# A change to a kernel

A Trainium2 kernel in raw Bass. Each change is traced through the code before it is run; then its result is given, and at the end why.

## The inputs

From the reference program:

~~~python
D_MODEL = 1024
BATCH = 1
SEQ = 256
DEPTH = 1
POOL_WIDTH = D_MODEL // 2
POOL_WINDOWS = (2, 4, 8, 16)
POOL_GROUPS = len(POOL_WINDOWS)
POOL_GC = POOL_WIDTH // POOL_GROUPS
HEAD_DIM = 64
ATTN_HEADS = (D_MODEL // 2) // HEAD_DIM
ATTN_WIDTH = ATTN_HEADS * HEAD_DIM
MOBA_BLOCK = 256
MOBA_TOPK = 3
QUERY_CHUNK = 64
ROPE_THETA = 500000.0
ROT_DIM = HEAD_DIM // 4
N_BRANCH = 2
IN_WIDTH = 2 * POOL_WIDTH + 4 * ATTN_WIDTH + N_BRANCH * D_MODEL
EPS = 1e-6
DEPTH_2 = 2
CHUNK = 64
Q_BLOCK = 128
N_HEADS_SB = 8
N_HEADS_DIFF = 4
N_HEADS_CHUNK = D_MODEL // HEAD_DIM
D_SB = N_HEADS_SB * HEAD_DIM
D_DIFF = N_HEADS_DIFF * 2 * HEAD_DIM
D_MIX = D_SB + D_DIFF
D_IN_EVEN = 3 * D_SB + 3 * D_DIFF
ROT_DIM_2 = HEAD_DIM // 4
LEFT_CHUNKS = 8
BAND = (LEFT_CHUNKS + 1) * CHUNK
REL_CLIP = 128
N_REL = 2 * REL_CLIP + 1
D_FF_DENSE = 2816
N_EXPERTS = 8
TOP_K = 2
D_FF_EXPERT = 3584
RMS_EPS = 1e-6
N_EVEN = (DEPTH_2 + 1) // 2
N_ODD = DEPTH_2 // 2
F32 = jnp.float32
DEPTH_3 = 2
def setup_inputs(seed=0):
    out = dict(first_inputs(seed))
    for name, value in second_inputs(seed + 1).items():
        if name != "x":
            out[name + "_2"] = value
    for name, value in third_inputs(seed + 2).items():
        if name != "x":
            out[name + "_3"] = value
    return out
def setup_inputs(seed=0):
    import zlib
    import numpy as np
    out = dict(_drawn_inputs(seed))
    spreads = {}
    factors = {'b_ada': 2.69,
     'ev_q_norm_2': 3.016,
     'od_attn_norm_2': 2.671,
     'od_q_norm_2': 3.609,
     'od_k_norm_2': 3.009,
     'nsa_pe_k_3': 64.0,
     'nsa_pe_v_3': 4.875,
     'norm_g_3': 3.029,
     'nsa_w_ck1_3': 4.294,
     'nsa_w_ck2_3': 4.076}
    for name, (base, spread) in spreads.items():
        noise = np.random.default_rng([zlib.crc32(name.encode()), seed]).standard_normal(out[name].shape)
        drawn = base * np.exp(spread * noise) if base else spread * noise
        out[name] = jnp.asarray(drawn.astype(out[name].dtype))
    for name, factor in factors.items():
        out[name] = (out[name] * factor).astype(out[name].dtype)
    return out
~~~

## The kernel

This version passes the check below. Parts that the changes do not touch are left out, as marked.

~~~python
from contextlib import ExitStack
import numpy as np
import concourse.bass as bass
from concourse import mybir
F32 = mybir.dt.float32
F32R = mybir.dt.float32r
BF16 = mybir.dt.bfloat16
I32 = mybir.dt.int32
ALU = mybir.AluOpType
ACT = mybir.ActivationFunctionType
AX = mybir.AxisListType
S = 256
TT = S // 128
D = 1024
KD = D // 128
# ... lines 16 to 25 left out
MOE_CHUNKS = 6 * CF
GATHER_AT = (12, 19, 26, 33)
TILE_MAX = 11
NCMP = 15
CPAD = 32
# ... lines 31 to 83 left out
def build(nc, t):
    ctx = ExitStack()
    with ctx:
        def sb(name, shape, dt=F32):
            return ctx.enter_context(nc.sbuf_tensor(name, shape, dt))
        def sem(name):
            return ctx.enter_context(nc.semaphore(name))
        X = sb("X", [128, TT, D])
        XTH = sb("XTH", [128, KD, S], F32R)
        XTL = sb("XTL", [128, KD, S], F32R)
# ... lines 94 to 98 left out
        O = sb("O", [128, TT, D])
# ... lines 100 to 102 left out
        ident = sb("ident", [128, 128])
# ... lines 104 to 111 left out
        scr = sb("scr", [128, 1920])
# ... lines 113 to 116 left out
        stat = sb("stat", [128, 64])
# ... lines 118 to 120 left out
        lam = sb("lam", [128, 4])
        posi = sb("posi", [128, TT], I32)
        bank = [ctx.enter_context(nc.psum_tensor(f"bank{b}", [128, 512], F32)) for b in range(8)]
        E = [scr[:, 384 * i:384 * i + 384] for i in range(3)]
        E_KEYS, E_COLS = KT[:, 4:6, :].rearrange("p a s -> p (a s)")[:, 0:384], P[:, 0, 512:896]
# ... lines 126 to 191 left out
        c_z4 = [cols(w["fox_w_in_3"], 3088 + 512 * i, 512) for i in range(2)]
# ... lines 193 to 210 left out
        c_z5 = [[half_cols(2608, 0)]]
# ... lines 212 to 229 left out
        consumed = sem("consumed")
# ... lines 231 to 252 left out
# ... lines 253 to 258 stand in the diff
        class Transposes:
            def __init__(self, items, split=False, banks=(4, 5, 6, 7)):
                self.banks = banks
                self.items, self.n, self.split = items, -(-len(items) // 2), split
                self.b, self.ba, self.bd = base["turn"], base["turn_act"], base["turn_dve"]
                self.na = self.n if split else (self.n + 1) // 2
                self.nd = self.n if split else self.n // 2
                base["turn"] += self.n
                base["turn_act"] += self.na
                base["turn_dve"] += self.nd
            def pe(self, pe, ready=lambda i: None, first=0, end=None):
                for i in range(first, self.n if end is None else end):
                    ready(i)
                    if i >= 4 and self.split:
                        pe.wait_ge(turn_dve, self.bd + i - 3)
                    elif i >= 4:
                        pe.wait_ge(turn_dve if i % 2 else turn_act, (self.bd if i % 2 else self.ba) + (i - 4) // 2 + 1)
                    for j, (src, _, _) in enumerate(self.items[2 * i:2 * i + 2]):
                        for tt in range(TT):
                            last = nc.tensor.transpose(self.at(i)[:, j * S + tt * 128:j * S + tt * 128 + 128],
                                                       src(tt), ident[:, :])
                    last.then_inc(turn_ready, 1)
            def act(self, act, first=0, end=None):
                for i in range(first, self.n if end is None else end, 1 if self.split else 2):
                    act.wait_ge(turn_ready, self.b + i + 1)
                    for j, (_, dest, scale) in enumerate(self.items[2 * i:2 * i + 2]):
                        last = nc.scalar.activation(dest[0] if self.split else dest, self.at(i)[:, j * S:j * S + S],
                                                    ACT.Copy, scale=1.0 if scale is None else scale)
                    last.then_inc(turn_act, 1)
# ... lines 288 to 311 left out
        class HeadTransposes:
            def __init__(self, queries, keys):
                self.groups = [(False, *q) for q in queries] + [(True, *k) for k in keys]
                self.n = len(self.groups)
                self.b, self.ba, self.bd = base["turn"], base["turn_act"], base["turn_dve"]
                self.na, self.nd = (self.n + 1) // 2, self.n // 2
                base["turn"] += self.n
                base["turn_act"] += self.na
                base["turn_dve"] += self.nd
            def pe(self, pe, first=0, end=None):
                for i in range(first, self.n if end is None else end):
                    key, srcs, _, _ = self.groups[i]
                    if i >= 4:
                        pe.wait_ge(turn_dve if i % 2 else turn_act, (self.bd if i % 2 else self.ba) + (i - 4) // 2 + 1)
                    for j, src in enumerate(srcs):
                        for tt in range(TT):
                            at_ = j * S + (1 - tt if key else tt) * 128
                            last = nc.tensor.transpose(bank[4 + i % 4][:, at_:at_ + 128], src(tt), ident[:, :])
                    last.then_inc(turn_ready, 1)
            def act(self, act, first=0, end=None):
                for i in range(first, self.n if end is None else end, 2):
                    key, _, dest, how = self.groups[i]
                    src = bank[4 + i % 4][:, :]
                    act.wait_ge(turn_ready, self.b + i + 1)
                    nc.scalar.activation(dest, src, ACT.Copy, scale=how).then_inc(turn_act, 1)
            def dve(self, dve, first=0, end=None):
                for i in range(first + 1, self.n if end is None else end, 2):
                    key, _, dest, how = self.groups[i]
                    src = bank[4 + i % 4][:, :]
                    dve.wait_ge(turn_ready, self.b + i + 1)
                    nc.vector.tensor_scalar(dest, src, how, None, ALU.mult).then_inc(turn_dve, 1)
# ... lines 343 to 348 left out
        def three(out, x, wt, k, start, stop, check=False):
            nc.tensor.matmul(out, x[0], wt[0][:, k, :], start=start, stop=False, skip_group_check=check)
# ... lines 351 to 358 stand in the diff
                steps = [(c, part) for part in range(2) for c in range(by_parts)]
                steps += [(c, part) for c in range(by_parts, len(self.jobs)) for part in range(len(self.jobs[c][0]))]
                for c, part in steps:
                    chunks, width, _, _ = self.jobs[c]
                    if part == 0 and c in beside:
                        beside[c]()
                    if part == 0 and c >= 2:
                        pe.wait_ge(proj_act, self.ba + c - 1)
                    n, k0, nk = chunks[part]
# ... lines 368 to 373 stand in the diff
                    for tt, k in order:
# ... lines 375 to 378 left out
# ... lines 379 to 390 stand in the diff
                                                    if self.scale is not None else 1.0)
                    last.then_inc(proj_act, 1)
                    if c in beside:
                        beside[c]()
            def dve(self, dve, beside={}, during={}):
                for c, (chunks, _, _, _) in enumerate(self.jobs):
                    split_until(dve, beyond(chunks[-1][0], SPLIT - 1))
                    if c in during:
                        during[c]()
                    if c in beside:
                        dve.wait_ge(proj_act, self.ba + c + 1)
                        beside[c]()
            def wait(self, eng):
                eng.wait_ge(proj_act, self.ba + len(self.jobs))
        class OutProduct:
            def __init__(self, chunks, lhs, outs=None, part_ps=None):
                self.chunks, self.lhs = chunks, lhs
                self.outs, self.part_ps = outs or (lambda half, tt: bank[2 * tt + half]), part_ps or out_ps
            def pe(self, pe, first=True, last_=True, operand=None, closes=False, between={}, late=None, other_tokens=None):
                total = self.chunks[-1][1] + self.chunks[-1][2]
                for n, k0, nk in self.chunks:
# ... lines 412 to 415 left out
                    wt = take(pe, n)
# ... lines 417 to 440 left out
            def __init__(self, units, dv, bias, finish, pe_mask=None, bias_ready=None, fourth=E_COLS, spare_ready=None):
                self.spare_ready = spare_ready
                self.units, self.dv, self.bias, self.finish = units, dv, bias, finish
                self.pe_mask, self.bias_ready = pe_mask, bias_ready
                self.E = E + [fourth]
                self.G = 512 // dv
                self.u, self.g = base["unit"], base["group"]
                base["unit"] += len(units)
                base["group"] += len(units) // self.G
# ... lines 450 to 501 left out
            def act(self, act):
                for i in range(len(self.units)):
                    g, uu = i // self.G, i % self.G
                    act.wait_ge(maxed, self.u + i + 1)
                    if uu == 0 and g >= 2:
                        act.wait_ge(grouped, self.g + g - 1)
                    for t0, (a, n) in enumerate(((0, 128), (128, 256))):
                        e = self.E[i % 4][:, a:a + n]
                        last = nc.scalar.activation(e, e, ACT.Exp, bias=nmax[:, i % 4, t0:t0 + 1], scale=-1.0,
                                                    accum_out=rs[:, g % 2, t0, uu:uu + 1])
                    last.then_inc(exped, 1)
# ... lines 513 to 564 left out
        def normed(gain, of=None):
            src = O if of is None else of
            return [(lambda tt, k=k: src[:, tt, k * 128:k * 128 + 128], xt_dest(k), gain and col(gain[0], gain[1] + k))
                    for k in range(KD)]
# ... lines 569 to 574 stand in the diff
        band_in, rel_in = sem("band_in"), sem("rel_in")
        ada_cols, ada_set, xn_set = sem("ada_cols"), sem("ada_set"), sem("xn_set")
        gate_ready, gate_ps, gate_set = sem("gate_ready"), sem("gate_ps"), sem("gate_set")
# ... lines 578 to 584 stand in the diff
        BAND = O_FLAT[:, 0:1536].rearrange("p (g n) -> p g n", g=4)
        GRP = O_FLAT[:, 1536:2048].rearrange("p (g n) -> p g n", g=4)
        C = vec[:, VEC_ROWS["c"][0]:VEC_ROWS["c"][0] + 8]
# ... lines 588 to 634 left out
        def values(c0, n):
# ... lines 636 to 642 stand in the diff
        TD2 = HeadTransposes(query_pairs(1536, 4, 4, -0.125), key_pairs(2048, 4, 4))
        st_z, st_ln, st_sp, st_r, st_w, st_v, st_done = (sem("st_" + x) for x in ("z", "ln", "sp", "r", "w", "v", "done"))
# ... lines 645 to 651 stand in the diff
            link(dve, nc.vector.tensor_scalar(odd, odd, lam[:, 0:1], None, ALU.mult))
# ... lines 653 to 669 left out
        def gate_bank(f, tt):
# ... lines 671 to 677 stand in the diff
        def rel_bias(i, t0):
# ... lines 679 to 682 left out
        A4 = Attention([(*head(h), values(2048 + 64 * h, 64)) for h in range(16)], 64, rel_bias,
# ... lines 684 to 691 stand in the diff
        m_silu, m_mul, m_T, m_Th, m_Tl = (sem("m_" + x) for x in ("silu", "mul", "T", "Th", "Tl"))
# ... lines 693 to 709 left out
        MM = pview(8).rearrange("p (t k) -> p t k", t=2)
# ... lines 711 to 732 left out
        rows = nc.dram_tensor("rows", ((TILE_MAX + 1) * 128, D), F32, kind="Internal").ap()
# ... lines 734 to 739 left out
        T6 = Transposes(normed(("norm3", 0), X), split=True)
        FX = O[:, :, 768:784]
        FA = O[:, :, 784:800]
# ... lines 743 to 749 stand in the diff
        def c_home(h0, j):
# ... lines 751 to 763 left out
        A6 = Attention([(*head(h), values(2048 + 64 * h, 64)) for h in range(16)], 64, c_bias,
# ... lines 765 to 775 stand in the diff
# ... lines 776 to 908 left out
        def square(act, tt, src, col0=0, to=1):
# ... lines 910 to 927 left out
        def add_to_x(dve, seam, last_part, T, before=lambda: None, beside=lambda: None, outs=lambda half, tt: bank[2 * tt + half]):
# ... lines 929 to 1239 left out
        def _(act):
# ... lines 1241 to 1277 left out
            for half_ in range(2):
                nc.scalar.activation(GATE[:, 512 * half_:512 * half_ + 512], bank[half_][:, :], ACT.Copy).then_inc(gate_set, 1)
# ... lines 1280 to 1294 left out
            def tables():
# ... lines 1296 to 1303 stand in the diff
                written[key] = counts["act"]
                ins.then_inc(act_chain, 1)
            def log_weights(heads):
# ... lines 1307 to 1313 left out
                st_write(("exp", heads[-1]), nc.scalar.activation(ST_E[heads[-1]], ST_E[heads[-1]], ACT.Exp, scale=-1.0))
                for i in heads:
# ... lines 1316 to 1322 stand in the diff
            log_weights(LAST_HEADS)
            for i in range(8):
                act.wait_ge(st_r, i + 1)
                nc.scalar.activation(ST_E[i], ST_BANK[i][:, 0:384], ACT.Exp).then_inc(st_w, 1)
# ... lines 1327 to 1364 left out
            nc.scalar.activation(RH, RW[:, :, :], ACT.Copy).then_inc(r_hi, 1)
# ... lines 1366 to 1374 left out
# ... lines 1375 to 1382 stand in the diff
            moe_tiles[act.engine] = tiles
            with act.Fori(0, tiles) as w:
                def hidden_hi(f):
                    act.wait_ge(m_T, w * CF + (f + 1))
                    nc.scalar.activation(MHT[f % 2][0], bank[4 + f % 2][:, :], ACT.Copy).then_inc(m_Th, 1)
                done = SPLIT
                for j, (f0, f1) in enumerate(pairs_):
# ... lines 1390 to 1392 left out
                    act.wait_ge(consumed, w * MOE_CHUNKS + (order_of(N0) + last_gate + 1))
                    if j:
                        act.wait_ge(m_mul, w * CF + f0)
                    for f in range(f0, f1):
                        nc.scalar.activation(MHID[:, f % 2, 0, :], bank[f % 2][:, :], ACT.Silu).then_inc(m_silu, 1)
# ... lines 1398 to 1406 left out
                act.wait_ge(consumed, w * MOE_CHUNKS + (order_of(N0) + MOE_CHUNKS))
                act.wait_ge(y_sent, 16 * w + 16)
                nc.scalar.activation(MY[:, 0:512], bank[6][:, :], ACT.Copy, scale=MG).then_inc(m_ya, 1)
# ... lines 1410 to 1414 left out
            def forget():
                act.wait_ge(f_in, 1)
# ... lines 1417 to 1423 stand in the diff
# ... lines 1424 to 1429 left out
            def block_hi(i, j):
# ... lines 1431 to 1433 left out
                nc.scalar.activation(XBH, block_tiles(i, j), ACT.Copy).then_inc(c_hi, 1)
            def hidden_act(i):
                used(act, c_ck1[2 * i + 1])
                nc.scalar.activation(CH[i], bank[4 + i][:, 0:256], ACT.Silu).then_inc(c_s, 1)
            def hidden_copy(i):
                act.wait_ge(c_hT, i + 1)
                nc.scalar.activation(CHT[i], bank[6 + i][:, 0:256], ACT.Copy).then_inc(c_hTh, 1)
            def weights_exp():
                for tt in range(TT):
                    act.wait_ge(q_m, tt + 1)
# ... lines 1444 to 1450 stand in the diff
# ... lines 1451 to 1464 left out
            nc.scalar.activation(X[:, 0, :], O[:, 0, :], ACT.Copy, scale=stat[:, 0:1]).then_inc(x_done, 1)
        @block.vector
        def _(dve):
# ... lines 1468 to 1481 left out
            for h in range(2):
# ... lines 1483 to 1494 left out
                for i in range(2 * h, 2 * h + 2):
# ... lines 1496 to 1501 left out
                    nc.vector.tensor_tensor(XTL[:, 2 * i:2 * i + 2, :], XT1[:, i // 2, i % 2 * 2:i % 2 * 2 + 2, :],
                                            XTH[:, 2 * i:2 * i + 2, :].bitcast(F32), ALU.subtract).then_inc(turn_dve, 1)
                if h == 0:
                    split_until(dve, c_in1[1][0][0] + 1)
            dve.wait_ge(gate_bias, 16)
# ... lines 1507 to 1513 stand in the diff
                    last = nc.vector.tensor_copy(scr[:, 256 * g:256 * g + 256],
# ... lines 1515 to 1585 left out
            for tt in range(TT):
                nc.vector.tensor_tensor(O[:, tt, :], X[:, tt, :], GAIN, ALU.mult).then_inc(y_half, 1)
# ... lines 1588 to 1598 left out
            def lambdas():
                dve.wait_ge(lam_in, 16)
                for k in range(2):
# ... lines 1602 to 1613 stand in the diff
            def rotate_heads():
# ... lines 1615 to 1621 stand in the diff
                    nc.vector.scalar_tensor_tensor(out=ST_E[i], in0=ST_BANK[i][:, 0:384], scalar=0.0, in1=ST_E[i],
# ... lines 1623 to 1673 left out
            add_product(dve, 2, DOWN[-1], T4)
# ... lines 1675 to 1681 stand in the diff
            nc.vector.tensor_tensor(RL, RW[:, :, :], RH.bitcast(F32), ALU.subtract).then_inc(r_lo, 1)
# ... lines 1683 to 1685 left out
            nc.vector.memset(stat[:, 60:61], 0.0).then_inc(p_free, 1)
# ... lines 1687 to 1709 left out
            dve.sem_inc(picked, 1)
            link(dve, nc.vector.tensor_scalar(OH1, RANK, 0.5, None, ALU.is_lt))
            dve.wait_ge(pos_ps, 1)
# ... lines 1713 to 1717 left out
            nc.vector.tensor_reduce(MM[:, :, 0], LG, AX.X, ALU.max)
# ... lines 1719 to 1725 stand in the diff
            nc.vector.tensor_reduce(XN_, OVER, AX.X, ALU.add)
# ... lines 1727 to 1738 left out
            nc.vector.tensor_copy(WORK[:, TILE_MAX:TILE_MAX + 1], XN_).then_inc(list_set, 1)
# ... lines 1740 to 1746 stand in the diff
            nc.vector.tensor_tensor(GW, OH1, spread(MM[:, :, 3]), ALU.mult)
            link(dve, nc.vector.tensor_tensor(TMP, OH2, spread(MM[:, :, 2]), ALU.mult))
# ... lines 1749 to 1751 left out
            dve.wait_ge(list_set, 1)
# ... lines 1753 to 1803 left out
            def forget():
                dve.wait_ge(f_ln, 1)
                nc.vector.scalar_tensor_tensor(out=FX, in0=FX, scalar=0.0, in1=FA, op0=ALU.min,
                                               op1=ALU.subtract).then_inc(f_log, 1)
# ... lines 1808 to 1821 left out
            def twice(pairs):
                for tt in range(TT):
                    for src, dest in pairs:
                        last = nc.vector.tensor_copy(dest(tt).rearrange("p (g a d) -> p g a d", g=4, a=2),
                                                     P[:, tt, src:src + 256].rearrange("p (g d) -> p g d", g=4)
                                                     .unsqueeze(2).to_broadcast([128, 4, 2, DH]))
                return last
# ... lines 1829 to 1831 left out
            def blocks(i, groups):
                dve.wait_ge(c_T, i + 1)
                for g in groups:
# ... lines 1835 to 1837 left out
                    for h in range(2):
                        rows = slice(64 * h, 64 * h + 64)
                        for j in range(2):
                            dest = block_tiles(i, j)[rows, :, g * CPAD:g * CPAD + NCMP]
# ... lines 1842 to 1845 left out
                if groups[-1] == 3:
                    dve.wait_ge(c_A, 4 * i + 4)
                    dve.sem_inc(c_full, 1)
            def block_lo(i, j):
# ... lines 1850 to 1856 stand in the diff
                rope(dve, P[:, :, 0:512], cos0, sin0, 8, TT)
# ... lines 1858 to 1864 stand in the diff
                split_until(dve, c_in5[3][1][0] + 1)
                blocks(1, range(2, 4))
            def turned_queries():
# ... lines 1868 to 1870 left out
            def compressed_keys():
                used(dve, c_ck2[0])
                link(dve, nc.vector.tensor_copy(KCN[:, 0, :], bank[6][:, 256:256 + DH]))
# ... lines 1874 to 1880 stand in the diff
# ... lines 1881 to 1884 left out
            def compressed_weights():
# ... lines 1886 to 1909 left out
            def weights_turned():
                for tt in range(TT):
                    dve.wait_ge(q_T, tt + 1)
                    nc.vector.tensor_copy(CPT[tt], bank[6 + tt][:, :]).then_inc(q_Tc, 1)
            P7.dve(dve, {0: doubled, 1: key_blocks, 2: value_blocks, 3: turned_queries, 4: compressed_keys,
                         5: compressed_turned}, {4: lambda: block_lo(1, 1), 6: compressed_weights, 7: weights_turned})
            TQ7.dve(dve, 4)
            for tt in range(TT):
                dve.wait_ge(q_v, tt + 1)
                ov = O[:, tt, :].rearrange("p (g r d) -> p r g d", g=4, r=4)
# ... lines 1920 to 1941 left out
        def _(pe):
            pe.wait_ge(vec_in, 16)
            pe.wait_ge(const_set, N_CONST)
            nc.tensor.transpose(bank[7][:, 0:NVEC_IN], O[0:NVEC_IN, 1, 0:128],
                                ident[0:NVEC_IN, 0:NVEC_IN]).then_inc(vec_ready, 1)
            def ada_columns(kind, h, out):
                pe.wait_ge(ada_summed, 2 * h + (1 if kind == "scale" else 2))
# ... lines 1949 to 1954 left out
            nc.tensor.transpose(bank[7][:, NVEC_IN:NVEC], LATE, ident[0:NVEC - NVEC_IN, 0:NVEC - NVEC_IN]).then_inc(vec_ready, 1)
# ... lines 1956 to 1959 left out
            def other_columns():
                T1.wait_tiles(pe, 4)
# ... lines 1962 to 1968 stand in the diff
                pe.wait_ge(band_in, 32)
                pe.wait_ge(proj_act, P1.ba + 4)
                TQ1.wait(pe)
                for g in range(4):
                    out = bank[4 + g // 2][:, 256 * (g % 2):256 * (g % 2) + 256]
                    nc.tensor.matmul(out, P[:, 0, g * 128:g * 128 + 128], BAND[:, g, 0:256], start=True, stop=False,
                                     skip_group_check=True)
# ... lines 1976 to 2012 left out
            def stick_scores(heads):
                for i0 in heads[::2]:
# ... lines 2015 to 2017 left out
                    for a in (0, 1):
                        for i in (i0, i0 + 1):
# ... lines 2020 to 2022 left out
                            else:
                                nc.tensor.matmul(z[:, 256:384], k[:, 0:128], q[:, 128:256], start=False, stop=True,
                                                 skip_group_check=True).then_inc(st_z, 1)
# ... lines 2026 to 2033 left out
            for i in range(8):
# ... lines 2035 to 2037 left out
                nc.tensor.matmul(r[:, 128:256], neg_ones[:, :], e[:, 256:384], start=False, stop=True,
                                 skip_group_check=True)
                nc.tensor.matmul(r[:, 256:384], neg_tri[:, :], e[:, 256:384], start=False, stop=True,
                                 skip_group_check=True).then_inc(st_r, 1)
            for j in range(8):
# ... lines 2043 to 2045 left out
                nc.tensor.matmul(bank[0][:, o], p[:, 0:128], v(0), start=True, stop=True, skip_group_check=True)
                nc.tensor.matmul(bank[1][:, o], p[:, 128:256], v(0), start=True, stop=False, skip_group_check=True)
# ... lines 2048 to 2054 stand in the diff
            TO2[0].wait(pe)
# ... lines 2056 to 2062 left out
            def hidden(chunks, outs, n, operand=None):
                for c, k0, nk in chunks:
                    wt = take(pe, c)
# ... lines 2066 to 2075 left out
            for f, (c0, n) in enumerate(ff):
# ... lines 2077 to 2085 left out
                for tt in range(TT):
                    for k in range(n // 128):
                        last = nc.tensor.transpose(bank[5 + 2 * tt][:, k * 128:k * 128 + 128],
                                                   HID[:, f % 2, tt, k * 128:k * 128 + 128], ident[:, :])
                last.then_inc(ffn_T, 1)
            pe.wait_ge(ffn_Tl, NF)
# ... lines 2092 to 2098 stand in the diff
            TO4[0].wait(pe)
# ... lines 2100 to 2189 left out
            late6 = late_tiles(pe, 4, T6)
            def forget_sums():
# ... lines 2192 to 2197 left out
                nc.tensor.matmul(bank[4][0:16, 128:256], FL(1), ident[:, :], start=False, stop=True,
                                 skip_group_check=True).then_inc(f_c, 1)
            def queries6():
                pe.wait_ge(f_cc, 1)
                pe.wait_ge(proj_act, P6.ba + 3)
                TQ6.pe(pe, 0, 4)
# ... lines 2204 to 2210 stand in the diff
            A6.pe(pe, lambda: (pe.wait_ge(g6, 1), TO6[0].pe(pe)))
            TO6[0].wait(pe)
            OUT6[0].pe(pe, last_=False, late=lambda: (pe.wait_ge(g6, 2), TO6[1].pe(pe)))
# ... lines 2214 to 2220 stand in the diff
                        at_n = (n % 2) * S + tt * 128
                        last = nc.tensor.transpose(bank[4 + n // 2][:, at_n:at_n + 128], twice_o(n)(tt), ident[:, :])
                    if n % 4 == 3:
                        last.then_inc(c_T, 1)
            def first_layer_part(i, j):
# ... lines 2226 to 2228 left out
                wt = take(pe, c_ck1[2 * i + j])
# ... lines 2230 to 2232 left out
                last.then_inc(consumed, 1)
# ... lines 2234 to 2239 left out
            def second_layer(i):
                pe.wait_ge(c_hTh, i + 1)
                wt = take(pe, c_ck2[i])
                for k in range(2):
                    for part in wt:
                        last = nc.tensor.matmul(bank[6 + i][:, 256:256 + DH], CHT[i][:, k * 128:k * 128 + 128],
                                                part[:, k, :].bitcast(F32), start=k == 0 and part is wt[0],
# ... lines 2247 to 2253 stand in the diff
            def turn_compressed():
                pe.wait_ge(c_roped, 1)
                nc.tensor.transpose(bank[6][:, 0:128], KCN.rearrange("p a d -> p (a d)"), ident[:, :]).then_inc(c_kT, 1)
            def compressed_scores():
                pe.wait_ge(c_kTc, 1)
                pe.wait_ge(c_s, 2)
                TQ7.wait_queries(pe)
                for tt in range(TT):
                    out = bank[4 + tt][:, :].rearrange("p (q r g c) -> p r g q c", q=2, r=2, g=4)
                    for g in range(4):
                        for r in range(2):
                            last = nc.tensor.matmul(out[:, r, g], QT[:, 2 * g + r, tt * 128:tt * 128 + 128], KCT[:, g, :, :],
                                                    start=True, stop=True, skip_group_check=True)
                    last.then_inc(q_s, 1)
            def turn_weights():
# ... lines 2269 to 2274 left out
            P7.pe(pe, T7, {2: raw_blocks, 3: lambda: first_layer_part(0, 0), (3, 1): lambda: first_layer_part(0, 1),
# ... lines 2276 to 2283 stand in the diff
                pe.wait_ge(proj_act, P7.ba + 7 + tt)
# ... lines 2285 to 2288 left out
            P7.wait(pe)
# ... lines 2290 to 2318 left out
~~~

## The check

Each version is built for the chip and then run in the instruction-level simulator with its race detector on. The run must end, and the outputs must be finite and agree with the reference within bounds. A version can fail by a data race, a semaphore race, a deadlock, NaN or inf, wrong values, a read of memory that it has not written, or a refusal by the build. The simulator fills memory that was never written with NaN and refuses most reads of bytes that still belong to an earlier tile.

## Change 1, to the kernel above

~~~diff
--- before.py
+++ after.py
@@ -253,6 +253,7 @@
         act_chain = sem("act_chain")
         turn_ready, turn_act, turn_dve = sem("turn_ready"), sem("turn_act"), sem("turn_dve")
         proj_act = sem("proj_act")
+        tall_set, tall_turned = sem("tall_set"), sem("tall_turned")
         scored, maxed, exped, turned, copied, valued, grouped = (
             sem(x) for x in ("scored", "maxed", "exped", "turned", "copied", "valued", "grouped"))
         base = {"turn": 0, "turn_act": 0, "turn_dve": 0, "proj_act": 0, "unit": 0, "group": 0}
@@ -351,8 +352,9 @@
             nc.tensor.matmul(out, x[0], wt[1][:, k, :], start=False, stop=False, skip_group_check=check)
             return nc.tensor.matmul(out, x[1], wt[0][:, k, :], start=False, stop=stop, skip_group_check=check)
         class Project:
-            def __init__(self, jobs, lhs, scale=None):
+            def __init__(self, jobs, lhs, scale=None, narrow=None, tall=None):
                 self.jobs, self.lhs, self.scale = jobs, lhs, scale
+                self.narrow, self.tall = narrow, tall
                 self.ba = base["proj_act"]
                 base["proj_act"] += len(jobs)
             def pe(self, pe, operand, beside={}, late=None, by_parts=0):
@@ -368,6 +370,9 @@
                     if (c, part) in beside:
                         beside[c, part]()
                     wt = take(pe, n)
+                    if c == self.narrow:
+                        self.columns(pe, wt)
+                        continue
                     order = [(tt, k) for tt in range(TT) for k in range(nk)]
                     if c == 0:
                         order = [(tt, k) for k in range(nk) for tt in range(TT)]
@@ -379,12 +384,39 @@
                         last = three(bank[(2 * c + tt) % 4][:, 0:width], self.lhs(k0 + k, tt), wt, k,
                                      k0 + k == 0, k0 + k == KD - 1, check=True)
                     last.then_inc(consumed, 1)
+            def columns(self, pe, wt):
+                out = bank[2 * self.narrow % 4][0:self.jobs[self.narrow][1], 0:S]
+                for k in range(KD):
+                    for j, (wk, x) in enumerate(((wt[0], XTH), (wt[1], XTH), (wt[0], XTL))):
+                        last = nc.tensor.matmul(out, wk[:, k, :], x[:, k, :], start=k == 0 and j == 0,
+                                                stop=k == KD - 1 and j == 2, skip_group_check=True)
+                last.then_inc(consumed, 1)
+            def narrow_tokens(self, tt):
+                width = self.jobs[self.narrow][1]
+                return bank[2 * self.narrow % 4 + 1][:, width * tt:width * tt + width]
+            def turn_columns(self, pe, n):
+                width = self.jobs[self.narrow][1]
+                pe.wait_ge(tall_set, n)
+                for tt in range(TT):
+                    last = nc.tensor.transpose(self.narrow_tokens(tt), self.tall[:, tt * 128:tt * 128 + 128],
+                                               ident[0:width, 0:width])
+                last.then_inc(tall_turned, 1)
+            def narrow_act(self, act, n):
+                _, width, dest, func = self.jobs[self.narrow]
+                act.wait_ge(tall_turned, n)
+                for tt in range(TT):
+                    last = nc.scalar.activation(dest(tt), self.narrow_tokens(tt), func,
+                                                scale=stat[:, self.scale + tt:self.scale + tt + 1])
+                last.then_inc(proj_act, 1)
             def act(self, act, beside={}, during={}):
                 for c, (chunks, width, dest, func) in enumerate(self.jobs):
                     split_until(act, beyond(chunks[-1][0], SPLIT - 1))
                     if c in during:
                         during[c]()
                     used(act, chunks[-1][0])
+                    if c == self.narrow:
+                        nc.scalar.activation(self.tall, bank[2 * c % 4][0:width, 0:S], ACT.Copy).then_inc(tall_set, 1)
+                        continue
                     for tt in range(TT):
                         last = nc.scalar.activation(dest(tt), bank[(2 * c + tt) % 4][:, 0:width], func,
                                                     scale=stat[:, self.scale + tt:self.scale + tt + 1]
@@ -569,6 +601,7 @@
         xt = lambda kt, tt: (XTH[:, kt, tt * 128:tt * 128 + 128], XTL[:, kt, tt * 128:tt * 128 + 128])
         pcol = lambda c0, n: (lambda tt: P[:, tt, c0:c0 + n])
         ss_ready, ms_ready = sem("ss_ready"), sem("ms_ready")
+        to_exp, exp_made, roped = sem("to_exp"), sem("exp_made"), sem("roped")
         x_ready, squared, x_half, y_half, x_done, o_copied, out_ps = (
             sem("norm_" + x) for x in ("x", "squared", "half", "y_half", "done", "copied", "out_ps"))
         PARTS = ((0, 0), (0, 1), (1, 0), (1, 1))
@@ -578,7 +611,6 @@
         T1 = Transposes([(lambda tt, k=k: XN[:, tt, k * 128:k * 128 + 128], xt_dest(k), None) for k in range(KD)], split=True)
         P1 = Project([(c_in1[i], 512, pcol(in1_order[i], 512), {512: ACT.Silu, 2560: ACT.Silu}.get(in1_order[i], ACT.Copy)
                        if in1_order[i] < 3072 else ACT.Sigmoid) for i in range(10)], xt)
-        roped1 = sem("roped1")
         TQ1 = HeadTransposes(query_pairs(1024, 4, 0, -0.125), key_pairs(1536, 4, 0))
         d_made, d_copied, y_made, y_gated = sem("d_made"), sem("d_copied"), sem("y_made"), sem("y_gated")
         O_FLAT = O[:, :, :].rearrange("p t n -> p (t n)")
@@ -636,7 +668,6 @@
             return lambda kt: P[:, kt, c0:c0 + n]
         A1 = Attention([(*head(h), values(2048 + 64 * h, 64)) for h in range(8)], 64, masked,
                        plain_finish(lambda: A1), bias_ready=mask_number(1), fourth=E_KEYS)
-        roped2 = sem("roped2")
         T2 = Transposes(normed(("g_final", 0), X), split=True)
         P2 = Project([(c_in2[i], 512, pcol(in2_order[i], 512), ACT.Copy) for i in range(6)], xt, scale=2)
         TS2 = HeadTransposes(query_pairs(0, 4, 0, 0.125), key_pairs(512, 4, 0))
@@ -645,7 +676,6 @@
         ST_BANK = [bank[b] for b in (4, 5, 6, 7, 0, 1, 2, 3)]
         FIRST, LAST_HEADS = range(6), range(6, 8)
         ST_E = [scr[:, 384 * i:384 * i + 384] for i in range(5)] + [O[:, 0, 512:896], O[:, 1, 512:896], O[:, 0, 0:384]]
-        lam_dot, lam_exp = sem("lam_dot"), sem("lam_exp")
         cs_ang, cs_set = sem("cs_ang"), sem("cs_set")
         def diff_finish(dve, g):
             odd = rr[:, :, 0:4].rearrange("p t (h m) -> p t h m", m=2)[:, :, :, 1]
@@ -671,7 +701,6 @@
             return bank[4 + 2 * tt] if f else bank[tt]
         def up_bank(f, tt):
             return bank[5 + 2 * tt] if f else bank[2 + tt]
-        roped4 = sem("roped4")
         T4 = Transposes(normed(("od_attn", 0), X), split=True)
         P4 = Project([(c_in3[i], 512, pcol(512 * i, 512), ACT.Copy) for i in range(6)], xt, scale=0)
         TQ4 = HeadTransposes(query_pairs(0, 8, 0, -0.125), key_pairs(1024, 8, 0))
@@ -684,8 +713,8 @@
                        plain_finish(lambda: A4), bias_ready=rel_ready)
         TO4, OUT4 = halves_out(c_out3)
         T5 = Transposes(normed(("od_ffn", 0), X), split=True)
-        lg_ps, lg_exp, lg_exped, picked, pos_ps, cnt_ps, list_set = (sem("moe_" + x) for x in
-                                                                    ("lg", "lgexp", "lgexped", "picked", "pos", "cnt", "list"))
+        lg_ps, picked, pos_ps, cnt_ps, list_set = (sem("moe_" + x) for x in
+                                                                    ("lg", "picked", "pos", "cnt", "list"))
         rw_in, r_hi, r_lo, lg_sum, lg_out = (sem("router_" + x) for x in ("in", "hi", "lo", "sum", "out"))
         RH, RL = (x[:, 0, 0:KD * NEXP].rearrange("p (k e) -> p k e", e=NEXP) for x in (HTH, HTL))
         m_sel, m_selg, m_x, m_xh, m_xl, m_ct, m_ctc = (sem("m_" + x) for x in ("sel", "selg", "x", "xh", "xl", "ct", "ctc"))
@@ -743,7 +772,8 @@
         FC = O[0:16, 0, 512:768]
         P6 = Project([(c_in4[0], 512, pcol(0, 512), ACT.Copy), (c_f, 16, lambda tt: FX[:, tt, :], ACT.Copy)]
                      + [(c_in4[i], 512, pcol(512 * i, 512), ACT.Copy) for i in range(1, 6)]
-                     + [(c_z4[i], 512, pcol(3072 + 512 * i, 512), ACT.Silu) for i in range(2)], xt, scale=0)
+                     + [(c_z4[i], 512, pcol(3072 + 512 * i, 512), ACT.Silu) for i in range(2)], xt, scale=0,
+                     narrow=1, tall=O[0:16, 1, 0:256])
         TQ6 = HeadTransposes(query_pairs(0, 8, 0, -0.125), key_pairs(1024, 8, 0))
         f_in, f_ln, f_log, f_c, f_cc = (sem("f_" + x) for x in ("in", "ln", "log", "c", "cc"))
         c_rows = nc.dram_tensor("c_rows", (16, S), F32, kind="Internal").ap()
@@ -765,11 +795,11 @@
                        plain_finish(lambda: A6), pe_mask=mask_past, bias_ready=c_ready)
         g6 = sem("g6")
         TO6, OUT6 = halves_out(c_out4)
-        roped7 = sem("roped7")
         T7 = Transposes(normed(("norm3", 8), X), split=True)
         P7 = Project([(c_in5[i], 512, pcol(in5_order[i], 512), ACT.Copy) for i in range(5)]
                      + [(c_g5, 48, pcol(2560, 48), ACT.Sigmoid)]
-                     + [(c_z5[i], 512, pcol(3072 + 512 * i, 512), ACT.Silu) for i in range(2)], xt, scale=0)
+                     + [(c_z5[i], 512, pcol(3072 + 512 * i, 512), ACT.Silu) for i in range(2)], xt, scale=0,
+                     narrow=5, tall=scr[0:48, 1664:1920])
         twice_p = lambda n: (lambda tt: P[:, tt, 4096 + 128 * n:4224 + 128 * n])
         twice_o = lambda n: (lambda tt: O[:, tt, 128 * n:128 * n + 128])
         TQ7 = HeadTransposes(query_pairs(0, 8, 0, -0.125),
@@ -1296,8 +1326,8 @@
                 act.wait_ge(cs_ang, 1)
                 link_act(act, nc.scalar.activation(cs2[:, 0, :], cs2[:, 0, :], ACT.Sin))
                 nc.scalar.activation(cs2[:, 1, :], cs2[:, 1, :], ACT.Sin).then_inc(cs_set, 1)
-                act.wait_ge(lam_dot, 1)
-                nc.scalar.activation(lam[:, 2:4], lam[:, 2:4], ACT.Exp).then_inc(lam_exp, 1)
+                act.wait_ge(to_exp, 1)
+                nc.scalar.activation(lam[:, 2:4], lam[:, 2:4], ACT.Exp).then_inc(exp_made, 1)
             written = {}
             def st_write(key, ins):
                 counts["act"] += 1
@@ -1316,7 +1346,7 @@
                     act.wait_ge(act_chain, written["exp", i])
                     nc.scalar.activation(ST_E[i], ST_E[i], ACT.Ln, bias=1.0).then_inc(st_ln, 1)
             def first_logs():
-                act.wait_ge(roped2, 1)
+                act.wait_ge(roped, 2)
                 log_weights(FIRST)
             P2.act(act, {1: tables, 2: lambda: roots(act, stat[:, 16:48]), 4: first_logs},
                    {4: lambda: TS2.act(act)})
@@ -1375,8 +1405,8 @@
             nc.scalar.activation(LGT, bank[0][0:NEXP, 0:S], ACT.Copy).then_inc(lg_out, 1)
             roots(act, stat[:, 0:2])
             moe_hi(act, 0, [2])
-            act.wait_ge(lg_exp, 1)
-            nc.scalar.activation(MM[:, :, 2], MM[:, :, 2], ACT.Exp).then_inc(lg_exped, 1)
+            act.wait_ge(to_exp, 2)
+            nc.scalar.activation(MM[:, :, 2], MM[:, :, 2], ACT.Exp).then_inc(exp_made, 1)
             gathered_hi(act, 0)
             act.wait_ge(list_set, 1)
             tiles = act.value_load(WORK[0:1, TILE_MAX:TILE_MAX + 1], min_val=NEXP, max_val=TILE_MAX)
@@ -1417,7 +1447,7 @@
                 link_act(act, nc.scalar.activation(FA, FX, ACT.Abs))
                 link_act(act, nc.scalar.activation(FA, FA, ACT.Exp, scale=-1.0))
                 nc.scalar.activation(FA, FA, ACT.Ln, bias=1.0).then_inc(f_ln, 1)
-            P6.act(act, {2: forget, 4: lambda: TQ6.act(act, 0, 4), 5: lambda: TQ6.act(act, 4)})
+            P6.act(act, {2: lambda: (P6.narrow_act(act, 1), forget()), 4: lambda: TQ6.act(act, 0, 4), 5: lambda: TQ6.act(act, 4)})
             A6.act(act)
             TO6[0].act(act)
             split_until(act, c_out4[2][0] + 1)
@@ -1444,7 +1474,7 @@
                     nc.scalar.activation(CS[tt], CS[tt], ACT.Exp).then_inc(q_e, 1)
             P7.act(act, {1: lambda: block_hi(0, 0), 2: lambda: block_hi(0, 1),
                          3: lambda: (TQ7.act(act, 0, 4), block_hi(1, 0)), 4: lambda: hidden_act(1),
-                         5: lambda: hidden_copy(1)},
+                         5: lambda: hidden_copy(1), 6: lambda: P7.narrow_act(act, 2)},
                    {3: lambda: hidden_act(0), 4: lambda: (hidden_copy(0), block_hi(1, 1)), 6: weights_exp})
             TQ7.act(act, 4)
             A7.act(act)
@@ -1507,7 +1537,7 @@
             dve.wait_ge(small_in, 48)
             def keys1():
                 rope(dve, P[:, :, 1536:2048], cos0, sin0, 8, TT)
-                dve.sem_inc(roped1, 1)
+                dve.sem_inc(roped, 1)
             def pooled():
                 dve.wait_ge(d_made, 1)
                 for g in range(4):
@@ -1602,12 +1632,12 @@
                     last = nc.vector.tensor_tensor_reduce(out=scr[:, 64 * k:64 * k + 64], in0=LAMS[:, 128 * k:128 * k + 64],
                                                           in1=LAMS[:, 128 * k + 64:128 * k + 128], scale=1.0,
                                                           scalar=0.0, op0=ALU.mult, op1=ALU.add, accum_out=lam[:, 2 + k:3 + k])
-                last.then_inc(lam_dot, 1)
+                last.then_inc(to_exp, 1)
             def first_sums():
                 dve.wait_ge(x_done, 2)
                 head_sums(dve, 1536)
             def scale_heads():
-                dve.wait_ge(lam_exp, 1)
+                dve.wait_ge(exp_made, 1)
                 link(dve, nc.vector.tensor_tensor(lam[:, 0:1], lam[:, 3:4], lam[:, 2:3], ALU.subtract))
                 link(dve, nc.vector.tensor_scalar(lam[:, 0:1], lam[:, 0:1], -LAM_INIT, None, ALU.add))
                 head_norm(dve, 1536, [(0, 8, "ev_q"), (8, 8, "ev_k")])
@@ -1615,7 +1645,7 @@
                 dve.wait_ge(cs_set, 1)
                 rope(dve, P[:, :, 1536:2048], cos2, sin2, 8, TT)
                 rope(dve, P[:, :, 2048:2560], cos2, sin2, 8, TT)
-                dve.sem_inc(roped2, 1)
+                dve.sem_inc(roped, 1)
             def soft_sums(heads):
                 for i in heads:
                     dve.wait_ge(st_ln, i + 1)
@@ -1675,7 +1705,7 @@
             rms(dve)
             P4.dve(dve, {1: lambda: head_sums(dve, 0), 2: lambda: head_norm(dve, 0, [(0, 16, "od_q")]),
                          3: lambda: head_sums(dve, 1024), 4: lambda: head_norm(dve, 1024, [(0, 16, "od_k")])})
-            dve.sem_inc(roped4, 1)
+            dve.sem_inc(roped, 1)
             P4.wait(dve)
             TQ4.dve(dve)
             dve.wait_ge(r_hi, 1)
@@ -1719,7 +1749,7 @@
             link(dve, nc.vector.scalar_tensor_tensor(out=LG2, in0=OH1, scalar=-BIG, in1=LG, op0=ALU.mult, op1=ALU.add))
             link(dve, nc.vector.tensor_reduce(MM[:, :, 1], LG2, AX.X, ALU.max))
             link(dve, nc.vector.tensor_tensor(MM[:, :, 2], MM[:, :, 1], MM[:, :, 0], ALU.subtract))
-            nc.vector.tensor_tensor(MM[:, :, 2], MM[:, :, 2], stat[:, 0:2], ALU.mult).then_inc(lg_exp, 1)
+            nc.vector.tensor_tensor(MM[:, :, 2], MM[:, :, 2], stat[:, 0:2], ALU.mult).then_inc(to_exp, 1)
             dve.wait_ge(cnt_ps, 1)
             link(dve, nc.vector.tensor_scalar(OVER, bank[4][:, 0:NEXP], 128.5, None, ALU.is_gt))
             link(dve, nc.vector.tensor_tensor(XP, TIES[:, :, 0:NEXP], OVER.unsqueeze(1).to_broadcast([128, NEXP, NEXP]), ALU.mult))
@@ -1740,7 +1770,7 @@
             link(dve, nc.vector.tensor_scalar(KS[:, :, NEXP:TILE_MAX], KS[:, :, NEXP:TILE_MAX], -128.0, None, ALU.add))
             gathered_lo(dve, 0)
             moe_lo(dve, 0, [2])
-            dve.wait_ge(lg_exped, 1)
+            dve.wait_ge(exp_made, 2)
             link(dve, nc.vector.tensor_scalar(MM[:, :, 3], MM[:, :, 2], 1.0, None, ALU.add))
             link(dve, nc.vector.reciprocal(MM[:, :, 3], MM[:, :, 3]))
             link(dve, nc.vector.tensor_tensor(MM[:, :, 2], MM[:, :, 2], MM[:, :, 3], ALU.mult))
@@ -1850,7 +1880,7 @@
                 dve.wait_ge(c_hi, 2 * i + j + 1)
                 nc.vector.tensor_tensor(XBL, block_tiles(i, j), XBH.bitcast(F32), ALU.subtract).then_inc(c_lo, 1)
             def doubled():
-                twice([(1024, lambda tt: O[:, tt, 0:512]), (1280, lambda tt: O[:, tt, 512:1024])]).then_inc(roped7, 1)
+                twice([(1024, lambda tt: O[:, tt, 0:512]), (1280, lambda tt: O[:, tt, 512:1024])]).then_inc(roped, 1)
             def key_blocks():
                 dve.wait_ge(ones_set, 14)
                 blocks(0, range(4))
@@ -1858,7 +1888,7 @@
                 block_lo(0, 0)
             def value_blocks():
                 rope(dve, P[:, :, 512:1024], cos0, sin0, 8, TT)
-                dve.sem_inc(roped7, 1)
+                dve.sem_inc(roped, 1)
                 block_lo(0, 1)
                 split_until(dve, c_ck1[1] + 1)
                 blocks(1, range(0, 2))
@@ -1874,7 +1904,7 @@
                 rope(dve, KCN[:, 0:1, :], con("ccos").unsqueeze(1), con("csin").unsqueeze(1), 1, 1)
                 nc.vector.tensor_copy(KCN[:, 1, :], KCN[:, 0, :]).then_inc(c_roped, 1)
                 keys(2048, 4608)
-                dve.sem_inc(roped7, 1)
+                dve.sem_inc(roped, 1)
             def compressed_turned():
                 dve.wait_ge(c_kT, 1)
                 for a in range(2):
@@ -1962,7 +1992,7 @@
                 ada_columns("scale", 1, bank[4])
                 ada_columns("shift", 1, bank[5])
             def heads1():
-                pe.wait_ge(roped1, 1)
+                pe.wait_ge(roped, 1)
                 pe.wait_ge(proj_act, P1.ba + 2)
                 TQ1.pe(pe)
             def differences():
@@ -2048,7 +2078,7 @@
                 nc.tensor.matmul(bank[1][:, o], p[:, 256:384], v(1), start=False, stop=True,
                                  skip_group_check=True).then_inc(st_v, 1)
                 if j == 1:
-                    pe.wait_ge(roped2, 1)
+                    pe.wait_ge(roped, 2)
                     TD2.pe(pe)
             TD2.wait(pe)
             A2.pe(pe, lambda: TO2[0].pe(pe))
@@ -2092,7 +2122,7 @@
             DOWN[-1].pe(pe, first=False, closes=True, between=early_tiles(pe, 2, T4))
             P4.pe(pe, T4, late=late_tiles(pe, 2, T4))
             P4.wait(pe)
-            pe.wait_ge(roped4, 1)
+            pe.wait_ge(roped, 3)
             TQ4.pe(pe)
             TQ4.wait(pe)
             A4.pe(pe, lambda: (pe.wait_ge(grouped, A4.g + 1), TO4[0].pe(pe)))
@@ -2204,7 +2234,7 @@
             def keys6():
                 pe.wait_ge(proj_act, P6.ba + 5)
                 TQ6.pe(pe, 4)
-            P6.pe(pe, T6, {4: forget_sums, 5: queries6, 6: keys6}, late6)
+            P6.pe(pe, T6, {(2, 1): lambda: P6.turn_columns(pe, 1), 4: forget_sums, 5: queries6, 6: keys6}, late6)
             P6.wait(pe)
             TQ6.wait(pe)
             pe.wait_ge(const_set, 11)
@@ -2214,7 +2244,7 @@
             OUT6[1].pe(pe, first=False, operand=TO6[1], closes=True, between=early_tiles(pe, 5, T7))
             late7 = late_tiles(pe, 5, T7)
             def raw_blocks():
-                pe.wait_ge(roped7, 1)
+                pe.wait_ge(roped, 4)
                 T7.wait(pe)
                 for n in range(8):
                     for tt in range(TT):
@@ -2247,7 +2277,7 @@
                                                 stop=k == 1 and part is wt[1], skip_group_check=True)
                 last.then_inc(consumed, 1)
             def turn_queries():
-                pe.wait_ge(roped7, 2)
+                pe.wait_ge(roped, 5)
                 pe.wait_ge(c_s, 1)
                 pe.wait_ge(c_full, 2)
                 TQ7.pe(pe, 0, 4)
@@ -2276,8 +2306,8 @@
                            4: turn_queries, (4, 1): lambda: (turn_hidden(0), first_layer_part(1, 0)),
                            5: lambda: (second_layer(0), first_layer_part(1, 1)),
                            6: lambda: (turn_hidden(1), turn_compressed()),
-                           (6, 1): lambda: (compressed_scores(), second_layer(1)), (7, 1): turn_weights}, late7)
-            pe.wait_ge(roped7, 3)
+                           (6, 1): lambda: (P7.turn_columns(pe, 2), compressed_scores(), second_layer(1)), (7, 1): turn_weights}, late7)
+            pe.wait_ge(roped, 6)
             pe.wait_ge(q_Tc, 2)
             TQ7.pe(pe, 4)
             for tt in range(TT):
~~~

### Trace

1. Hunks in order.
- New semaphores `tall_set`, `tall_turned`.
- `Project.__init__` takes `narrow` and `tall`.
- `Project.pe` sends job `narrow` to `columns` and then runs `continue`.
- New `columns`, `narrow_tokens`, `turn_columns`, `narrow_act`. `Project.act` copies the tall result at `c == self.narrow` and runs `continue`.
- `roped1/2/4/7` become `roped`. `lam_dot` and `lg_exp` become `to_exp`. `lam_exp` and `lg_exped` become `exp_made`.
- P6: `narrow=1`, `tall=O[0:16, 1, 0:256]`. P7: `narrow=5`, `tall=scr[0:48, 1664:1920]`.
- ACT calls: P6 key 2 gains `narrow_act(act, 1)`, P7 key 6 gains `narrow_act(act, 2)`.
- PE calls: P6 key (2, 1) and P7 key (6, 1) gain `turn_columns`. Wait values on `roped` become 1 to 6.

2. Merged `roped`. DVE increments it in order: `keys1` 1, `rotate_heads` 2, after `P4.dve` 3, `doubled` 4, `value_blocks` 5, `compressed_keys` 6. The waits are `heads1` 1, `first_logs` 2, the PE before `TD2.pe` 2, before `TQ4.pe` 3, `raw_blocks` 4, `turn_queries` 5, before the last TQ7 part 6. One engine raises it, and each value names the old event. The mapping holds.

3. Merged `to_exp` and `exp_made`. DVE raises `to_exp` in `lambdas` (1) and at the logit difference (2). ACT answers each with `exp_made` 1 and 2. DVE waits for 1 in `scale_heads` before it can reach the second raise. The counts agree.

4. Shapes of `columns` for P6. `out = bank[2][0:16, 0:256]` is 1 KiB per partition, inside one 2 KiB bank. The stationary `wk[:, k, :]` is [128, 16] and the moving `x[:, k, :]` is [128, 256], giving [16, 256]. Start is at k=0, j=0 and stop at k=7, j=2. For P7, 10 % 4 = 2, so bank 2 has 48 rows. The turned tokens go to bank 3, at columns 0:32 or 0:96. The transpose input is [16, 128] or [48, 128] with an identity of that width, giving [128, 16] or [128, 48]. These are legal. The definitions of `c_f` and `c_g5` are left out, so whether each is one chunk of eight k-tiles is not visible.

5. Space for `tall`. `scr` is 1920 wide and `E` uses 0:1152, so 1664:1920 is in bounds. Whether CS, CPT or CH use those columns during P7 is in lines left out. Nothing is concluded there.

6. P6 increments of `proj_act`. Job 0 gives ba+1. Job 1 does only the tall copy. Job 2 gives ba+2, and `beside[2]` then runs `narrow_act`, which gives ba+3. The PE at c=3 waits `self.ba + c - 1` = ba+2, then writes banks (6+0)%4 = 2 and (6+1)%4 = 3. Bank 2's tall copy is ahead of job 2's increment in ACT's strict FIFO. Is bank 3's read by `narrow_act` covered? Its increment is ba+3, which the PE has not awaited. The only other order could come from `take` on a weight chunk that ACT splits after `narrow_act`; `SPLIT`, `beyond` and `take` are left out. This is a possible race, and the tt=0 matmuls into bank 2 come first and give ACT time.

7. Remaining P6 waits. At c=4, ba+3 covers jobs 0, 2 and the narrow one. `queries6` at ba+3 has jobs 0 and 2, which hold the queries. `keys6` at ba+5 has jobs up to 4. `beside` has no key 1 in `P6.act`, so the `continue` skips nothing. `turn_columns(pe, 1)` waits `tall_set` 1, raised before ACT's job 2 needs anything, so P6 does not block.

8. P7 on ACT. The signature is `def act(self, act, beside={}, during={})`. The first dictionary is `beside`: keys 1, 2, 3, 4, `5: lambda: hidden_copy(1)`, and 6. The second is `during`: 3, 4, `6: weights_exp`. At c=5, what runs? `used`, then the tall copy with `tall_set`, then `continue`. The lines `if c in beside: beside[c]()` stand after the `continue`, so `hidden_copy(1)` is never issued.

9. Who else supplies it? `hidden_copy` is the printed source of `c_hTh`: `hidden_copy(0)` in `during[4]` raises it to 1, and the value 2 had to come from key 5. The PE at (6, 1) calls `second_layer(1)`, which runs `pe.wait_ge(c_hTh, i + 1)` = 2. That wait has no printed increment left. The PE then never issues the rest of job 6, so ACT's `used` of job 6's last chunk cannot pass either.

10. A second, independent ring in P7. DVE's `Project.dve` is unchanged: at c=5, `compressed_turned` is in its `beside`, so it runs `dve.wait_ge(proj_act, self.ba + c + 1)` = ba+6. Values reached on ACT are c=0..4 giving ba+5 and c=5 giving nothing. The next increment is after job 6's activations.

11. Before that, ACT at c=6 enters `during[6]`, `weights_exp`, which does `act.wait_ge(q_m, tt + 1)`. The `q_m` producer is DVE's softmax part, `compressed_weights`, in DVE's `during[6]`; its body is left out but it comes after `beside[5]` in DVE's program. So DVE waits for ba+6, which stands behind ACT's wait for `q_m`, which stands behind DVE. Before the change job 5 itself raised ba+6, and the ring was open. `narrow_act(act, 2)` sits in `beside[6]`, after job 6, and cannot help.

12. Other waits at P7. The PE at c=7 waits ba+6 and would write bank 3 while `narrow_act` may read it, the same shape as step 6; it is not reached. `ba + 7 + tt` in the tail is not reached either.

13. Ranking. The bank 3 race in P6 is earlier in the program, but depends on the unseen weight split order. The P7 stall is certain on every schedule: a skipped `hidden_copy(1)` leaves `c_hTh` at 1, and DVE, ACT and `proj_act` close a ring of their own. The forecast is a deadlock in P7, with the bank 3 race as the alternative.

Verdict before the run: it deadlocks (chance of passing: 2 in 100).

### Result

The version failed with a data race.

~~~text
RaceCondition: Single-core race (core 0)
READ(O) without proper synchronization with prior op WRITE(O) which is Activation instruction #938, but this READ is only synchronized with Activation instructions through #937.
Prior Instruction I-2254 : ACT Activation wait:S[tall_turned]>=1 out=[dt.float32@O_set+768:[[2048, 128], [1, 16]]] in=[dt.float32@bank3_set:[[512, 128], [1, 16]], 0, dt.float32@stat_set:[[64, 128], [1, 1]], 0] func=ActivationFunctionType.Copy 
Current Instruction I-4240 : DVE TensorTensor wait:S[proj_act]>=24 out=[dt.float32@O_set+768:[[2048, 128], [1, 16]]] in=[dt.float32@O_set+768:[[2048, 128], [1, 16]], dt.float32@small_set+384:[[400, 128], [1, 16]]] op=AluOpType.add 
~~~

## Trying a fix

The message is cut to one pair: ACT writes `FX` (O+768) from bank 3 after `tall_turned` >= 1, as Activation #938, while the DVE add waits `proj_act` >= 24 and is ordered only through #937. P1, P2 and P4 raise 10+6+6=22, so 24 is `P6.ba + 2`, likely the wait of `Project.dve` for job 1. The `continue` leaves job 1 uncounted: job 2 raises 24, and `narrow_act`, called after it from key 2, raises 25. Step 6 counted this but looked only at bank 3. P7 repeats the slip: job 5's turn comes after job 6, and `hidden_copy(1)` is skipped (steps 8 to 11). A repair must restore job order in `proj_act`. Running `narrow_act` from the narrow job's own `beside` does so without changing any waiter.

~~~diff
--- before.py
+++ after.py
@@ -417,4 +417,5 @@
                     if c == self.narrow:
                         nc.scalar.activation(self.tall, bank[2 * c % 4][0:width, 0:S], ACT.Copy).then_inc(tall_set, 1)
+                        beside[c]()
                         continue
                     for tt in range(TT):
@@ -1448,5 +1449,5 @@
                 link_act(act, nc.scalar.activation(FA, FA, ACT.Exp, scale=-1.0))
                 nc.scalar.activation(FA, FA, ACT.Ln, bias=1.0).then_inc(f_ln, 1)
-            P6.act(act, {2: lambda: (P6.narrow_act(act, 1), forget()), 4: lambda: TQ6.act(act, 0, 4), 5: lambda: TQ6.act(act, 4)})
+            P6.act(act, {1: lambda: P6.narrow_act(act, 1), 2: forget, 4: lambda: TQ6.act(act, 0, 4), 5: lambda: TQ6.act(act, 4)})
             A6.act(act)
             TO6[0].act(act)
@@ -1475,5 +1476,5 @@
             P7.act(act, {1: lambda: block_hi(0, 0), 2: lambda: block_hi(0, 1),
                          3: lambda: (TQ7.act(act, 0, 4), block_hi(1, 0)), 4: lambda: hidden_act(1),
-                         5: lambda: hidden_copy(1), 6: lambda: P7.narrow_act(act, 2)},
+                         5: lambda: (hidden_copy(1), P7.narrow_act(act, 2))},
                    {3: lambda: hidden_act(0), 4: lambda: (hidden_copy(0), block_hi(1, 1)), 6: weights_exp})
             TQ7.act(act, 4)
~~~

`ba+2` in P6 and `ba+6` in P7 again mean that the narrow result is written, so the DVE add, the bank 3 reuse and both P7 rings are covered. The new risk is that ACT and DVE now wait until the PE has passed the first part of the next job; that needs its weights split one chunk ahead, likely given `SPLIT - 1`. The columns of `scr` that P7's `tall` uses stay unproven and weigh most. Chance of passing: 75 in 100.

The patched version passed the check.

The run bears out the patched order: by the code both narrow jobs raise `proj_act` in job order, and P7 runs through; the patched version was not run on a chip. It cures the fault; ACT now waits for the PE's turn of the narrow result before job 2 in P6 and job 6 in P7. That a repair must restore job order is too strict: waits for a higher count in the readers could order P6 as well. The forecast credits `ba+6` with both P7 rings; it opens the ring of steps 10 and 11. The stall of step 9 is a missing increment, and it ends because `beside[5]` runs `hidden_copy(1)` again. The split-ahead was a guess at left-out lines, and other uses of P7's `scr` columns would stand in left-out lines too; the run found no fault in either. No hunk ran alone.

## Why change 1 failed

A wait on a count orders the waiter only after the increments that it counts and after what is ordered before them; the message's "only synchronized with" line shows this. Before the change job 1's own activations wrote `FX` and raised the count, so the value that DVE awaited named the write it needed.

P7 carries a second fault by the code, which the race stopped the run from reaching: a `continue` in a loop also drops, for that job, every call below it in the body, and a wait for a count that is no longer reached never passes.

The race would exist on a chip too: the engines meet only through semaphores, so DVE could add the bias to old bytes and ACT then overwrite the sum (not run on a chip).

The trace in hindsight. Step 7 stopped short. It had the shifted order from step 6, but tested only PE waits. It never asked who reads `FX`, although `dve.wait_ge(proj_act, self.ba + c + 1)` and DVE's use of `FX` in `forget` are printed.

Step 6 saw the same shift for bank 3, then softened it with "give ACT time", which is timing and orders nothing. Step 13 ranked P7's stall above a P6 fault that comes earlier in every engine's program.

Steps 8 to 10 hold by the printed code, and step 11 takes the producer of `q_m` from a left-out body; that hang was not run, since the race stopped the run first. The patched version has neither it nor the bank 3 gap: `beside[c]()` stands before the `continue`, and the narrow job is counted before the next job's activations.

To carry over. When a change delays one job's result but keeps a shared count, list every value of the count with the instruction that now raises it, and check the waits of every engine, including those on the delayed output. An earlier access that no wait orders can stop the run before a later hang, however certain that hang is.
